# A change to a kernel

A Trainium2 kernel in Tile. Each change is traced through the code before it is run; then its result is given, and at the end why.

## The inputs

From the reference program:

~~~python
D_MODEL = 1024
BATCH = 1
SEQ = 256
DEPTH = 1
N_META = 16
HEAD_DIM = 64
ATTN_HEADS = (D_MODEL // 2) // HEAD_DIM
KV_HEADS = 2
GQA_GROUP = ATTN_HEADS // KV_HEADS
ATTN_WIDTH = ATTN_HEADS * HEAD_DIM
KV_WIDTH = KV_HEADS * HEAD_DIM
LRU_WIDTH = D_MODEL // 2
LRU_BLOCKS = 8
LRU_BLOCK = LRU_WIDTH // LRU_BLOCKS
LRU_C = 8.0
CONV_WIDTH = 4
WINDOW = 128
BLOCK = 128
PAD = BLOCK - N_META
MIX_WIDTH = ATTN_WIDTH + LRU_WIDTH
IN_WIDTH = ATTN_WIDTH + 2 * KV_WIDTH + 2 * LRU_WIDTH
D_FF = 4 * D_MODEL
EPS = 1e-6
NEG = -1e30
HEAD_DIM_2 = 128
N_HEADS_MOBA = 8
N_HEADS_GDN = 8
MOBA_WIDTH = N_HEADS_MOBA * HEAD_DIM_2
GDN_WIDTH = N_HEADS_GDN * HEAD_DIM_2
MOBA_BLOCK = 256
MOBA_TOPK = 3
MOBA_Q_CHUNK = 32
GDN_CHUNK = 64
ROPE_THETA = 10000.0
D_FF_2 = -(-8 * D_MODEL // (3 * 256)) * 256
PLE_DIM = 256
IN_SIZES = (MOBA_WIDTH, MOBA_WIDTH, MOBA_WIDTH, 3 * GDN_WIDTH, GDN_WIDTH,
            N_HEADS_GDN, N_HEADS_GDN, D_MODEL, D_MODEL)
IN_WIDTH_2 = int(sum(IN_SIZES))
def setup_inputs(seed=0):
    out = dict(first_inputs(seed))
    for name, value in second_inputs(seed + 1).items():
        if name != "x":
            out[name + "_2"] = value
    return out
def setup_inputs(seed=0):
    import zlib
    import numpy as np
    out = dict(_drawn_inputs(seed))
    spreads = {}
    factors = {'b_a': 30.738, 'b_x': 8.0, 'attn_sinks': 8.0}
    for name, (base, spread) in spreads.items():
        noise = np.random.default_rng([zlib.crc32(name.encode()), seed]).standard_normal(out[name].shape)
        drawn = base * np.exp(spread * noise) if base else spread * noise
        out[name] = __import__('jax').numpy.asarray(drawn.astype(out[name].dtype))
    for name, factor in factors.items():
        out[name] = (out[name] * factor).astype(out[name].dtype)
    return out
~~~

## The kernel

This version passes the check below. Parts that the changes do not touch are left out, as marked.

~~~python
from contextlib import ExitStack
import numpy as np
import concourse.bass as bass
from concourse import mybir
from concourse._compat import with_exitstack
F32 = mybir.dt.float32
F32R = mybir.dt.float32r
BF16 = mybir.dt.bfloat16
AF = mybir.ActivationFunctionType
ALU = mybir.AluOpType
AX = mybir.AxisListType
PSUM = bass.MemoryType.PSUM
P = 128
D = 1024
KD = D // P
T = 256
NM = 16
GW = 544
TM = T + NM
EPS = 1e-6
NEG = -1e30
NW, NR, NG, TAIL = 9, 3, 38, 5
HOP, AHEAD, SLACK, LEAD, URGENT = 0.2, 1.2, 0.0, 1.4, 2
ADD, SUB, MUL, MAX = ALU.add, ALU.subtract, ALU.mult, ALU.max
CST = {}
_off = 0
for _n, _w in (("mask_a", 144), ("mask_b", 256), ("mask_c", 256), ("mle", 128), ("mgt", 128),
               ("lvl", 3 * 128), ("nsl", 128), ("bd", 128), ("eye", 16), ("tri", 128), ("cos", 256), ("sin", 256)):
    CST[_n] = (_off, _w)
    _off += _w
NCST = _off
VEC = {}
_off = 0
for _n, _w in (("conv_w", 16), ("conv_b", 4), ("b_a", 4), ("b_x", 4), ("lam", 4), ("conv2", 96), ("gdn", 1)):
    VEC[_n] = (_off, _w)
    _off += _w
NVEC = _off
ROWS = {"g_pre_mix": 0, "g_post_mix": 1, "g_pre_ffn": 2, "g_post_ffn": 3, "ln_pre_mix": 4,
        "ln_post_mix": 5, "ln_pre_ffn": 6, "ln_post_ffn": 7, "ln_ple": 8}
WARM, KEEP = 8, (1, 1)
FIRST = "x0 x1 x2 x3 k0 k1 q0 q1 y0 y1"
MIXED = "01234567"
ORDER = "0 1 ga 2 3 pa z gb"
SAME = dict(act=0.1, dve=0.12, pool=0.1, pe=0.0, dma=0.0)
class Clock:
    def __init__(self):
        self.now = dict.fromkeys(("act", "dve", "pool", "pe", "dma"), 0.0)
        self.done, self.read, self.by = {}, {}, {}
        self.bank, self.user = {}, {}
    def of(self, *tiles):
        return max((self.done.get(t.tensor.name, 0.0) for t in tiles), default=0.0)
    def step(self, eng, cost, outs, ins):
        t = self.now[eng]
        for n in ins:
            t = max(t, self.done.get(n, 0.0) + (HOP if self.by.get(n) != eng else SAME[eng]))
            if n in self.bank:
                t = max(t, self.bank[n] if self.user.get(n) != eng else 0.0)
        for n in outs:
            if n in self.bank:
                t = max(t, self.read.get(n, 0.0), self.done.get(n, 0.0) if self.by.get(n) != eng else 0.0)
        end = t + cost
        self.now[eng] = end - 2.0 if eng == "dma" else end
        for n in ins:
            self.read[n] = max(self.read.get(n, 0.0), end)
            if n in self.bank:
                self.bank[n], self.user[n] = end, eng
        for n in outs:
            self.done[n], self.by[n] = end, eng
class Soon(tuple):
    pass
class Timed:
    def __init__(self, clock, eng, name):
        self.clock, self.eng, self.name = clock, eng, name
    def __getattr__(self, op):
        call = getattr(self.eng, op)
        def f(*args, **kw):
            r = call(*args, **kw)
            aps = [(k, x) for k, x in list(enumerate(args)) + list(kw.items()) if hasattr(x, "tensor")]
            outs = [x.tensor.name for k, x in aps if k in (0, "out", "accum_out")]
            ins = [x.tensor.name for k, x in aps if k not in (0, "out", "accum_out")]
            o = args[0] if args else kw["out"]
            n = o.free_size()
            if "dma" in op:
                self.clock.step("dma", 2.0 + 3.1e-6 * n * o.partition_size() * 4, outs, ins)
                return r
            if self.name == "pe":
                if op == "transpose":
                    cost = 0.11
                elif kw["rhs"].dtype == F32R:
                    cost = max(0.104, 0.422e-3 * n)
                else:
                    cost = max(0.207, 1.69e-3 * n)
            elif self.name == "act":
                cost = 0.06 + 0.833e-3 * n + (0.093 if "accum_out" in kw else 0.0)
            elif self.name == "dve":
                m = max(x.free_size() for k, x in aps)
                cost = 0.07 + 1.04e-3 * m + (0.06 if op == "scalar_tensor_tensor" else 0.0)
            else:
                cost = 0.46 if kw.get("op") == ALU.pow else 0.09 + 2.1e-3 * n
            self.clock.step(self.name, cost, outs, ins)
            return r
        return f
@with_exitstack
def griffin_then_moba_gdn_kernel(ctx: ExitStack, tc, a, out):
    nc = tc.nc
    clk = Clock()
    act, dve, pool, pe, dma = (Timed(clk, e, n) for e, n in (
        (nc.scalar, "act"), (nc.vector, "dve"), (nc.gpsimd, "pool"), (nc.tensor, "pe"), (nc.sync, "dma")))
    cp = ctx.enter_context(tc.tile_pool(name="cp", bufs=1))
    wp = ctx.enter_context(tc.tile_pool(name="wp", bufs=NW))
    hp = ctx.enter_context(tc.tile_pool(name="hp", bufs=1))
    pp = ctx.enter_context(tc.tile_pool(name="pp", bufs=8, space=PSUM))
    dp = ctx.enter_context(tc.tile_pool(name="dp", bufs=1, space=bass.MemoryType.DRAM))
    ctx.enter_context(tc.manual_schedule())
    def pt():
        t = pp.tile([P, 512], F32, tag="ps", name="ps")
        clk.bank[t.tensor.name] = 0.0
        return t
    def gt(n=512, dt=F32, nm="g"):
        return hp.tile([P, GW], dt, tag="g", name=nm, bufs=NG)[:, :n]
    def gr(nm="gr"):
        return [gt(dt=F32R, nm=nm) for _ in range(2)]
    def small(nm, shape, bufs=1):
        return hp.tile(list(shape), F32, tag=nm, name=nm, bufs=bufs)
    def a3(ap, n):
        return ap.rearrange("p (a b) -> p a b", a=n)
    def bc4(ap, n=4):
        return ap.unsqueeze(1).to_broadcast([P, n, ap.shape[1]])
    def bcr(ap, n, w=P):
        return ap.unsqueeze(2).to_broadcast([P, n, w])
    def blk(j):
        return slice(j * P, (j + 1) * P)
    def sub(tiles, k):
        if k // 2 >= len(tiles) or tiles[k // 2] is None:
            return None
        return [x[:, (k % 2) * T:(k % 2 + 1) * T] for x in tiles[k // 2]]
    def mm(o, l, r, start=True, stop=True):
        pe.matmul(o, lhsT=l, rhs=r, start=start, stop=stop)
    def mm3(o, l, r, start, stop):
        mm(o, l[0], r[0], start, False)
        mm(o, l[0], r[1], False, False)
        mm(o, l[1], r[0], False, stop)
    def hilo(src, hi, lo, eng=None):
        act.activation(hi, src, AF.Copy)
        (eng or dve).tensor_tensor(lo, src, hi.bitcast(F32), op=SUB)
    def tr4(src):
        ps = pt()
        for j in range(4):
            pe.transpose(ps[:, blk(j)], src[:, blk(j)], ident)
        return ps
    ident = cp.tile([P, P], F32, name="ident")
    cst = cp.tile([P, NCST], F32, name="cst")
    vec = cp.tile([P, NVEC], F32, name="vec")
    bcv = cp.tile([P, 24], F32, name="bcv")
    mhalf = cp.tile([P, 8], F32, name="mhalf")
    ones = cp.tile([P, 1], F32, name="ones")
    def C(n, i=0, w=None):
        o, full = CST[n]
        return cst[:, o + i:o + i + (full if w is None else w)]
    def V(n, i, w=1):
        o, _ = VEC[n]
        return vec[:, o + i:o + i + w]
    jobs, posts, sides = [], [], []
    END = object()
    pos = dict(dma=0, prep=0, base=0, use=0, free=0)
    flat, raws, wts, half, extras, lows = [], {}, {}, [], {}, []
    def job(srcs, fn):
        jobs.append((srcs, fn))
    def weight_dma():
        i = pos["dma"]
        if i < len(flat):
            raws[i] = wp.tile([P, D], F32, tag="raw", name="raw", bufs=NR)
            clk.now["dma"] = max([clk.now["dma"]] + lows[i - NR:i - NR + 1] * (i >= NR))
            dma.dma_start(raws[i], flat[i])
            pos["dma"] += 1
            if i in extras:
                extras[i]()
    def low_eng(i, j):
        return pool if (i, j) in ((0, 0), (1, 0), (1, 1)) else dve
    def prep():
        i = pos["prep"]
        if not half:
            assert i < pos["free"] + NW
            while pos["dma"] <= i:
                weight_dma()
            half[:] = [wp.tile([P, D], F32R, tag=n, name=n) for n in ("whi", "wlo")]
            hilo(*[x[:, 0:512] for x in [raws[i]] + half], low_eng(i, 0))
            return
        hilo(*[x[:, 512:D] for x in [raws.pop(i)] + half], low_eng(i, 1))
        lows.append(clk.of(half[1]))
        wts[i] = tuple(half)
        half.clear()
        pos["prep"] += 1
        while pos["dma"] < min(len(flat), pos["prep"] + NR):
            weight_dma()
    def arrival():
        return clk.of(raws[pos["prep"]]) if pos["prep"] in raws else 1e9
    def prefetch():
        while pos["prep"] < min(len(flat), pos["free"] + NW) and (
                pos["prep"] < pos["use"] + URGENT or
                max(clk.now["act"], clk.now["dve"], arrival()) < clk.now["pe"] + AHEAD):
            prep()
    def weight(j):
        i = pos["base"] + j
        pos["use"] = max(pos["use"], i + 1)
        while pos["prep"] <= i:
            prep()
        return wts[i]
    def free(j):
        pos["free"] = pos["base"] + j
        for i in [i for i in wts if i < pos["free"]]:
            del wts[i]
    def advance(s):
        y = next(s[1], END)
        if y is END:
            sides.remove(s)
        else:
            s[0] = () if y is None else y if isinstance(y, (tuple, list)) else (y,)
        return y is not END and y is not None
    def side(g, first=False):
        s = [(), g]
        sides.insert(0 if first else len(sides), s)
        advance(s)
    def tick(weights=True):
        for fn in posts[:]:
            posts.remove(fn)
            fn()
        for s in sides[:]:
            while s in sides and clk.of(*s[0]) + HOP <= clk.now["pe"] + (LEAD if isinstance(s[0], Soon) else SLACK):
                if not advance(s):
                    break
        if weights:
            prefetch()
    def idle():
        for fn in posts[:]:
            posts.remove(fn)
            fn()
        ts = [clk.of(*s[0]) + HOP for s in sides]
        if ts:
            i = ts.index(min(ts))
            clk.now["pe"] = max(clk.now["pe"], ts[i])
            advance(sides[i])
        prefetch()
    def run():
        for srcs, _ in jobs:
            flat.extend(srcs)
        for srcs, fn in jobs:
            if pos["base"]:
                tick()
            fn()
            free(len(srcs))
            pos["base"] += len(srcs)
        while posts or sides:
            idle()
    def kview(w, n):
        return [[x[:, i * (D // n):(i + 1) * (D // n)] for i in range(n)] for x in w]
    def gain(n, scale=None, eng=dma):
        t = [gt(nm="gain") for _ in range(2)]
        for j in range(2):
            eng.dma_start(t[j], a["rows"][ROWS[n], j * 512:(j + 1) * 512].partition_broadcast(P))
            if scale is not None:
                pool.tensor_scalar(t[j], t[j], scale, None, op0=MUL)
        return t
    def pow_mhalf(dst, ss, scale, eps, eng):
        r, c = ss.shape
        ms = small("ms", (P, 8), 8)
        eng.tensor_scalar(ms[:r, :c], ss, scale, eps, op0=MUL, op1=ADD)
        pool.tensor_tensor(dst, ms[:r, :c], mhalf[:r, :c], op=ALU.pow)
    def sq_half(ss, j, src):
        r = src.shape[0]
        junk = hp.tile([P, 512], BF16, tag="junk", name="junk", bufs=2)
        act.activation(junk[:r], src, AF.Square, scale=1.0 / 32, accum_out=ss[:r, j:j + 1])
    def rstd(ss, r, eps):
        ms = small("ms", (P, 8), 8)
        dve.scalar_tensor_tensor(ms[:r, 0:1], in0=ss[:r, 0:1], scalar=eps, in1=ss[:r, 1:2], op0=ADD, op1=ADD)
        pool.tensor_tensor(ms[:r, 1:2], ms[:r, 0:1], mhalf[:r, 0:1], op=ALU.pow)
        return ms[:r, 1:2]
    def norm_of(hv, eps=EPS):
        ss = small("ss", (P, 2), 8)
        for j in range(2):
            sq_half(ss, j, hv[j])
        return rstd(ss, hv[0].shape[0], eps)
    def now(g):
        for _ in g:
            pass
    def u_T(us, dst, col):
        r = us[0].shape[0]
        for j in range(2):
            yield us[j]
            ps = a3(pt(), 4)
            for k in range(4):
                pe.transpose(ps[:, k, :r], us[j][:, blk(k)], ident[:r, :r])
            hilo(ps[:, :, :r], dst[0][:, 4 * j:4 * j + 4, col:col + r], dst[1][:, 4 * j:4 * j + 4, col:col + r])
    def uT_tiles():
        return [hp.tile([P, KD, TM], F32R, tag=f"uT{i}", name=f"uT{i}") for i in range(2)]
    def ucol(u, c0, n):
        return lambda k: [x[:, k, c0:c0 + n] for x in u]
    def ws_pair(src, rhs, post):
        st = {}
        def fn(m):
            if m == 0:
                st["ps"] = pt()
            w = kview(weight(0), KD)
            for k in range(KD):
                mm3(st["ps"][:, m * T:(m + 1) * T], [x[k] for x in w], when(lambda: rhs(k)), k == 0, k == KD - 1)
                if k % 2:
                    tick()
            if m == 1:
                posts.append(lambda: post(st["ps"]))
        for m in range(2):
            job([src[m]], lambda m=m: fn(m))
    def ws_one(src, rhs, n, post):
        def fn():
            ps = pt()
            w = kview(weight(0), KD)
            for k in range(KD):
                mm3(ps[:, :n], [x[k] for x in w], rhs()(k), k == 0, k == KD - 1)
                if k % 2:
                    tick()
            posts.append(lambda: post(ps))
        job([src], fn)
    def tok_mm(ps, t, kk, w, u, cols=slice(0, 512)):
        w = kview(w, 2)
        for k in range(2):
            mm3(ps[t][:, 0:cols.stop - cols.start], [x[:, 2 * kk + k, blk(t)] for x in u], [x[k][:, cols] for x in w],
                kk == 0 and k == 0, kk == 3 and k == 1)
            tick()
    def tok_group(src, u, post):
        st = {}
        def fn(kk):
            if kk == 0:
                st["ps"] = [pt(), pt()]
            for t in range(2):
                tok_mm(st["ps"], t, kk, weight(0), u())
                if kk == 3:
                    posts.append(lambda t=t: post(st["ps"], t))
        for kk in range(4):
            job([src[kk]], lambda kk=kk: fn(kk))
    def tok_split(groups, after=None, cut=()):
# ... lines 340 to 342 left out
            def part(g, t, ks):
                u = U.get("next") or U["u"]
                for kk in ks:
                    c = 0
                    for x, n in zip(ps[g][t], widths[g]):
                        cols = slice(c, c + n)
                        tok_mm({t: x}, t, kk, weight(4 * g + kk), u, cols)
                        if kk == 3:
                            posts.append(lambda x=x, cols=cols: groups[g][1]({t: x}, t, *([cols] if cut else [])))
                        c += n
# ... lines 353 to 368 left out
    def when(u):
        while u() is None:
            idle()
        return u()
    def ko1(acc, w, u, j, t, first, last):
        mm3(acc[t][j], [x[:, blk(t)] for x in u], [x[j] for x in w], first, last)
    def ko(acc, src, u, first):
        def fn():
            if first:
                acc[:] = [[pt(), pt()] for t in range(2)]
            w = kview(weight(0), 2)
            for t in range(2):
                for j in range(2):
                    ko1(acc, w, when(u), j, t, first, False)
                    tick()
        job([src], fn)
# ... lines 385 to 401 left out
    def chain_norm(g1, hv, eps, g2, dst, raw_T=False):
# ... lines 403 to 431 left out
        return chain
    def softplus(dst, src, n):
        e = small("sp_e", (P, 16))[:, :n]
        act.activation(e, src, AF.Abs)
        act.activation(e, e, AF.Exp, scale=-1.0)
# ... lines 437 to 447 left out
        pool.tensor_scalar(s, src, 0.0, None, op0=MAX)
        pool.tensor_tensor(dst, s, p, op=ADD)
    def softmax4(parts, scale, sink, norm):
        mx = small("s_m", (P, 4), 4)
        sm = small("s_r", (P, 8), 4)
        for i, (s, src, mask, red) in enumerate(parts):
# ... lines 454 to 473 left out
    hh = [hp.tile([P, D], F32, name=f"h{t}") for t in range(2)]
    h = [[x[:, 0:512], x[:, 512:1024]] for x in hh]
    e_d = dp.tile([P, 2048], F32, name="e_d")
    praw = gt()
    wab = [gt() for i in range(2)]
    U = {}
    G = {}
    xmt = wp.tile([P, D], F32, tag="whi", name="xmt")
# ... lines 482 to 484 left out
    xg = wp.tile([P, D], F32, tag="wlo", name="xg")
# ... lines 486 to 495 left out
    def lru_consts():
        dve.tensor_scalar(hb, V("b_a", 0, 8), 0.5, None, op0=MUL)
        dve.tensor_scalar(nl, V("lam", 0, 4), -1.0, None, op0=MUL)
        softplus(spl, nl, 4)
        pool.tensor_scalar(c4[:, 0:4], spl, -4.0, None, op0=MUL)
        pool.tensor_scalar(c4[:, 4:8], spl, 4.0, None, op0=MUL)
    def x_dma():
        dma.dma_start(hh[1], a["x"][P:T, :])
    def vec_dma():
        dma.dma_start(vec, a["vec"])
    def attn_dma():
        dma.dma_start(bcv, a["bc"].partition_broadcast(P))
        dma.dma_start(cst[:, :400], a["cst"][:, :400])
    def cst_dma():
        dma.dma_start(cst[:, 400:], a["cst"][:, 400:])
    extras.update({0: x_dma, 1: vec_dma, 3: lambda: dma.dma_start(wab[0], a["wab"][0]), 4: lambda: dma.dma_start(wab[1], a["wab"][1]),
                   7: attn_dma, 20: cst_dma})
    def start():
# ... lines 514 to 518 left out
        for _ in range(WARM):
            mm(gps[0][:, 0:P], warm, warm)
        for j in range(2):
            mm(gps[j], warm, xg[:, j * 512:(j + 1) * 512])
        def keep(n):
            for _ in range(n):
                mm(accs[1][1][:, 0:P], warm, warm)
        def square(hv):
            ss = small("ss", (P, 2), 8)
            for j in range(2):
                sq_half(ss, j, hv[j])
            return ss
        def scaled(hv, rs, j0=0):
            r = hv[0].shape[0]
            us = [gt(nm="u")[:r] for x in hv]
            for j, x in enumerate(hv):
                dve.scalar_tensor_tensor(us[j], in0=x, scalar=rs, in1=gps[j0 + j][:r], op0=MUL, op1=MUL)
            return us
        def ple(c, j, ts=(0, 1)):
            w = kview(wts.get(pos["base"] + c) or half, 2)
            for t in ts:
                ko1(accs, w, [x[:, c * T:(c + 1) * T] for x in pT], j, t, c == 0, c == 1)
        ss0 = square(h[0])
        rs0 = rstd(ss0, P, EPS)
        pT = gr()
        hilo(praw, *pT)
        ssm = square(xm)
        us0 = scaled(h[0], rs0)
# ... lines 547 to 553 left out
        keep(KEEP[1])
        now(t0)
        ss1 = square(h[1])
        usm = scaled(xm[:1], rsm)
# ... lines 558 to 563 left out
        us1 = scaled(h[1], rs1)
        now(u_T(usm, u, 0))
        now(u_T(us1, u, NM + P))
        ple(1, 0)
        prep()
        prep()
        ple(1, 1)
        def spill():
            lru_consts()
            for t in range(2):
                for j in range(2):
                    yield
                    ev = gt(nm="ev")
                    act.activation(ev, accs[t][j], AF.Copy)
                    k = 2 * t + j
                    dma.dma_start(e_d[:, k * 512:(k + 1) * 512], ev)
        side(spill())
    job([a["wple"][0], a["wple"][1]], start)
    w1 = a["w1in"]
    S1 = dict(q=[], kv=[], mix=[None] * 4, lru=[], conv=[])
    def uc(c0, n):
        return lambda k: [x[:, k, c0:c0 + n] for x in U["u"]]
    def kv_post(c, ps):
        t = gt(TM)
        act.activation(t, ps[:, :TM], AF.Copy)
        S1["kv"].append(t)
        if c == 1:
            side(v_tok(t))
    def v_tok(vT):
        yield vT
        ps = pt()
        pe.transpose(ps[:NM, 0:P], vT[:, 0:NM], ident)
        for t in range(2):
            pe.transpose(ps[:, blk(1 + t)], vT[:, NM + t * P:NM + (t + 1) * P], ident)
        vtok = S1["vtok"] = a3(gt(3 * P), 3)
        dve.tensor_copy(vtok[:NM, 0, :], ps[:NM, 0:P])
        dve.tensor_copy(vtok[:, 1:3, :], a3(ps[:, P:3 * P], 2))
    def attn(j):
        qt, kT = S1["q"][j], S1["kv"][0]
        yield qt, kT
        pss = [pt(), pt()]
        for t in range(2):
            for b in range(2):
                r = slice(64 * b, 64 * b + 64)
                c, c0 = (slice(0, 144), 0) if t == 0 else (slice(144, 400), NM)
                mm(pss[b][:, c], qt[r, blk(t)], kT[r, c0:c0 + c.stop - c.start])
        sink = bcv[:, j:j + 5:4].unsqueeze(2).to_broadcast([P, 2, 2])
        s = [gt(400), gt(400)]
# ... lines 612 to 617 left out
        for b in range(2):
# ... lines 619 to 621 left out
            for kt in range(2):
                pe.transpose(ps[1][:, blk(2 * b + kt)], p1[:, blk(kt)], ident)
        act.activation(pT_[0][:, 0:T], ps[0][:, 0:T], AF.Copy)
        act.activation(pT_[0][:NM, T:], ps[0][:NM, T:], AF.Copy)
        act.activation(pT_[1], ps[1], AF.Copy)
        while "vtok" not in S1:
            yield
        vtok = S1["vtok"]
        yield [vtok] + pT_
        po = pt()
        for b in range(2):
            r = slice(64 * b, 64 * b + 64)
            def pv(i, k, n=P):
                return pT_[i][:n, blk(k)]
            mm(po[r, 0:P], vtok[:NM, 0, r], pv(0, 2 + b, NM), True, False)
            mm(po[r, 0:P], vtok[:, 1, r], pv(0, b), False, True)
            mm(po[r, P:T], vtok[:, 1, r], pv(1, 2 * b), True, False)
            mm(po[r, P:T], vtok[:, 2, r], pv(1, 2 * b + 1), False, True)
        if S1["mix"][j // 2] is None:
            S1["mix"][j // 2] = gr("mixT")
        hilo(po[:, :T], *sub(S1["mix"], j))
    def q_post(c, ps):
        x = gt()
        act.activation(x, ps, AF.Copy)
        S1["q"] += [x[:, 0:T], x[:, T:2 * T]]
        for m in range(2):
            side(attn(2 * c + m))
    def xr_post(j, ps):
        c, m = divmod(j, 2)
        if m == 0:
            S1["lru"].append(dict(xc=gt(GW), at=gt(GW), m2=gt(GW), th=[gt(GW), gt(GW)]))
        L = S1["lru"][c]
        cols = slice(m * TM, (m + 1) * TM)
        x = L["xc"][:, cols]
        act.activation(x, ps[:, :TM], AF.Identity, scale=V("conv_w", 12 + j), bias=V("conv_b", j))
        for s in (1, 2, 3):
            dve.scalar_tensor_tensor(x[:, s:], in0=ps[:, :TM - s], scalar=V("conv_w", 4 * (3 - s) + j),
                                     in1=x[:, s:], op0=MUL, op1=ADD)
        side(lru_gates(L, j, cols))
    def lru_gates(L, j, cols):
        yield L["xc"]
        pg = []
        for i in range(2):
            pg.append(pt())
            mm(pg[i][:, :TM], wab[i][:, blk(j)], L["xc"][:, cols])
        for i in range(2):
            act.activation(L["th"][i][:, cols], pg[i][:, :TM], AF.Tanh, scale=0.5, bias=hb[:, 4 * i + j:4 * i + j + 1])
        act.activation(L["at"][:, cols], L["th"][0][:, cols], AF.Exp, scale=c4[:, j:j + 1], bias=c4[:, j:j + 1])
        act.activation(L["th"][0][:, cols], L["th"][0][:, cols], AF.Tanh, scale=c4[:, 4 + j:5 + j],
                       bias=c4[:, 4 + j:5 + j])
        if j % 2 == 0:
            return
# ... lines 674 to 678 left out
        if j == 1:
            return
        yield [X["m2"] for X in S1["lru"]]
        for X in S1["lru"]:
            act.activation(X["m2"], X["m2"], AF.Sqrt, scale=0.0625)
        yield [X["m2"] for X in S1["lru"]]
        for X in S1["lru"]:
            pool.tensor_tensor(X["xc"], X["xc"], X["m2"], op=MUL)
            for m in range(2):
# ... lines 688 to 690 left out
    def yr_post(c, ps):
        y, y2 = gt(), gt()
        act.activation(y, ps, AF.Copy)
        act.activation(y2, ps, AF.Square)
        side(rec(c, y, y2))
    def rec(c, y, y2):
        yield y2
        dve.tensor_scalar(y2, y2, 0.044715, 1.0, op0=MUL, op1=ADD)
        pool.tensor_tensor(y2, y2, y, op=MUL)
        yield y2
        act.activation(y2, y2, AF.Tanh, scale=float(np.sqrt(2.0 / np.pi)))
        yield y2
        dve.scalar_tensor_tensor(y, in0=y2, scalar=1.0, in1=y, op0=ADD, op1=MUL)
        while "done" not in S1["lru"][c]:
            yield
        yield S1["lru"][c]["m2"]
        pool.tensor_tensor(a3(y, 2), a3(y, 2), a3(S1["lru"][c]["m2"], 2)[:, :, NM:], op=MUL)
        yield y
        t = gr("mixT")
        hilo(y, *t)
        S1["mix"][2 + c] = t
    for part in FIRST.split():
        c = int(part[1])
        if part[0] == "x":
            ws_one(w1[c], lambda: uc(0, TM), TM, lambda ps, c=c: xr_post(c, ps))
        elif part[0] == "k":
            ws_one(w1[4 + c], lambda: uc(0, TM), TM, lambda ps, c=c: kv_post(c, ps))
        elif part[0] == "q":
            ws_pair(w1[6 + 2 * c:8 + 2 * c], uc(NM, T), lambda ps, c=c: q_post(c, ps))
        else:
            ws_pair(w1[10 + 2 * c:12 + 2 * c], uc(NM, T), lambda ps, c=c: yr_post(c, ps))
    def gains(*names):
        def load():
            for key, n in names:
                new = gain(n)
                if key in G:
                    G[key][:] = new
                else:
                    G[key] = new
        return load
    def new_u():
        if "next" not in U:
            U["next"] = uT_tiles()
        return U["next"]
    def boundary_chain(eps):
        g1, g2 = [None, None], [None, None]
        return g1, g2, chain_norm(g1, h, eps, g2, new_u)
    def kouter(src, us, chain, load):
        acc = []
        n = len(us)
        for c in range(n - TAIL):
            ko(acc, src[c], us[c], c == 0)
            if c == 0:
                posts_at(load)
        ko_tail(acc, [src[c] for c in range(n - TAIL, n)], us[n - TAIL:], chain)
    def posts_at(fn):
        srcs, body = jobs[-1]
        def wrapped():
            posts.append(fn)
            body()
        jobs[-1] = (srcs, wrapped)
    def load_gains(pairs_):
        def load():
            for dst, n in pairs_:
                dst[:] = gain(n)
        return load
    g1, g2, ch = boundary_chain(EPS)
    kouter([a["w1out"][int(c)] for c in MIXED], [lambda c=int(c): sub(S1["mix"], c) for c in MIXED], ch,
           load_gains([(g1, "g_post_mix"), (g2, "g_pre_ffn")]))
    def hm4(t, r, hms):
        ps = tr4(r)
        for c in range(2):
            hilo(a3(ps[:, c * T:(c + 1) * T], 2), *[a3(x, 2)[:, :, blk(t)] for x in hms[c]])
    def ffn(n, first, up, down, chain, load):
        acc = []
        hms = [None] * n
        first(hms)
        def u_of(k):
            return lambda: sub(hms, k)
        done = 0
        nd = 2 * n
        for c in range(2, n + 1):
            if c < n:
                up(c, hms)
            if c == 4:
                posts_at(load)
            while done < min(2 * c if c > 2 else 2, nd - TAIL) and done < 2 * (c - 1) + (0 if c < n else 2):
                ko(acc, down[done], u_of(done), done == 0)
                done += 1
# ... lines 780 to 783 left out
    def hm_of(r, c, hms):
        t = gr("hm")
        hilo(r, *t)
        hms[c] = t
    def first1(hms):
        def post(ps, t):
            if t == 0:
                hms[0], hms[1] = gr("hm"), gr("hm")
            x = gt()
            act.activation(x, ps[t], AF.Relu)
            dve.tensor_tensor(x, x, x, op=MUL)
            def g_():
                yield x
                hm4(t, x, hms)
            side(g_())
        tok_split([(a["ff1t"][0], post)])
    def up1(c, hms):
        def post(ps):
            r = gt()
            act.activation(r, ps, AF.Relu)
            dve.tensor_tensor(r, r, r, op=MUL)
            hm_of(r, c, hms)
        ws_pair(a["ff1"][2 * c:2 * c + 2], uc(0, T), post)
    g1, g2, ch = boundary_chain(EPS)
    ffn(16, first1, up1, a["ff2"], ch, load_gains([(g1, "g_post_ffn"), (g2, "ln_pre_mix")]))
    beta, hbeta, gl, xx, eg, es = (small(n, (P, 2, 8)) for n in ("beta", "hbeta", "gl", "xx", "eg", "es"))
    glr = [hp.tile([P, 2, 8], F32R, name=f"glr{i}") for i in range(2)]
    mle = hp.tile([P, P], F32R, name="mle")
    nbe, ea, hgn = small("nbe", (P, 8)), small("ea", (P, 8)), small("hgn", (P, 1))
    def f2(ap):
        return ap.rearrange("p a b -> p (a b)")
    def gdn_gates():
        raw = gt(P)
        act.dma_start(raw, a["wba"])
        yield raw
        wba = [x[:, :P] for x in gr()]
        hilo(raw, *wba)
        yield wba
        ps = pt()
        for k in range(KD):
            mm3(ps[:16, 0:T], [x[:, 16 * k:16 * k + 16] for x in wba], uc(0, T)(k), k == 0, k == KD - 1)
        ba = gt()
        act.activation(ba[:16, 0:T], ps[:16, 0:T], AF.Copy)
        yield ba
        ps = pt()
        for t in range(2):
            pe.transpose(ps[:, t * 16:(t + 1) * 16], ba[:16, blk(t)], ident[:16, :16])
        for t in range(2):
            act.activation(hbeta[:, t, :], ps[:, t * 16:t * 16 + 8], AF.Tanh, scale=0.5)
            dve.tensor_tensor(xx[:, t, :], ps[:, t * 16 + 8:t * 16 + 16], bcv[:, 16:24], op=ADD)
        act.activation(ea, bcv[:, 8:16], AF.Exp)
        dve.tensor_scalar(beta, hbeta, 0.5, 0.5, op0=MUL, op1=ADD)
        dve.tensor_scalar(hbeta, hbeta, 0.25, 0.25, op0=MUL, op1=ADD)
# ... lines 837 to 840 left out
        for t in range(2):
            dve.scalar_tensor_tensor(gl[:, t, :], in0=gl[:, t, :], scalar=-1.0, in1=ea, op0=MUL, op1=MUL)
        hilo(f2(gl), f2(glr[0]), f2(glr[1]))
        act.activation(mle, C("mle"), AF.Copy)
        yield gl
        ps = pt()
        mm(ps[:, 0:16], C("mle"), f2(gl))
        mm(ps[:, 16:32], C("mgt"), f2(gl))
        act.activation(f2(eg), ps[:, 0:16], AF.Exp)
        act.activation(f2(es), ps[:, 16:32], AF.Exp)
        dve.scalar_tensor_tensor(nbe, in0=beta[:, 1, :], scalar=-1.0, in1=eg[:, 1, :], op0=MUL, op1=MUL)
    def rope_half(ps, t, dst):
        x = a3(ps[t], 4)
        dve.tensor_tensor(a3(dst, 4), x, bc4(C("cos", t * P, P)), op=MUL)
        tmp = gt()
        for i in range(2):
            dve.tensor_tensor(a3(tmp, 4)[:, :, 64 * i:64 * i + 64], x[:, :, 64 - 64 * i:128 - 64 * i],
                              bc4(C("sin", t * P + 64 * i, 64)), op=MUL)
        pool.tensor_tensor(dst, dst, tmp, op=ADD)
    def moba2(q, k, v, i, dst):
        yield q + k
        c = [blk(2 * i + b) for b in range(2)]
        qk = []
        for src in (q, k):
            ps = pt()
            for b in range(2):
                for t in range(2):
                    pe.transpose(ps[:, blk(2 * b + t)], src[t][:, c[b]], ident)
            x = gt()
            act.activation(x, ps, AF.Copy)
            qk.append(x)
        yield qk
        pss = [pt(), pt()]
        for t in range(2):
            n = (t + 1) * P
            for b in range(2):
                mm(pss[t][:, b * n:(b + 1) * n], qk[0][:, blk(2 * b + t)], qk[1][:, b * T:b * T + n])
        s = [gt(T), gt()]
        pr = [s[t][:, b * n:(b + 1) * n] for t, n in ((0, P), (1, T)) for b in range(2)]
# ... lines 880 to 887 left out
        pT_ = [gt(), gt()]
        act.activation(pT_[0][:, 0:T], ps[0][:, 0:T], AF.Copy)
        act.activation(pT_[1], ps[1], AF.Copy)
        yield pT_ + v
        po = pt()
        for b in range(2):
            mm(po[:, b * T:b * T + P], v[0][:, c[b]], pT_[0][:, blk(b)])
            for kt in range(2):
                mm(po[:, b * T + P:(b + 1) * T], v[kt][:, c[b]], pT_[1][:, blk(2 * b + kt)], kt == 0, kt == 1)
        t = gr("yaT")
        hilo(po, *t)
        dst.append(t)
    S2 = dict(ya=[], yb=[None] * 4, ma=[], gz=[], tgb=[], mg=[], qkv=[{}, {}], f=[None] * 4)
    def tok_post(n, i, ps, t):
        x = S2["qkv"][i].setdefault(n, [None, None])
        x[t] = gt()
        if n == "v":
            act.activation(x[t], ps[t], AF.Copy)
        else:
            rope_half(ps, t, x[t])
        if n == "v" and t == 1:
            grp = [S2["qkv"][i][m] for m in "qkv"]
            for j in range(2):
                side(moba2(*grp, j, S2["ya"]))
            S2["qkv"][i] = None
    def tok_args(n, i):
        return a["w2" + n][i], lambda ps, t: tok_post(n, i, ps, t)
    tok_split([tok_args("q", 0), tok_args("k", 0)], lambda: side(gdn_gates()))
    for n, i in (("v", 0), ("q", 1), ("k", 1), ("v", 1)):
        tok_group(tok_args(n, i)[0], lambda: U["u"], tok_args(n, i)[1])
    def tanh_post(lst):
        def post(ps):
            t = gt()
            act.activation(t, ps, AF.Tanh, scale=0.5)
            lst.append(t)
        return post
    def pa_post(c):
        def post(ps):
            dve.scalar_tensor_tensor(S2["ma"][c], in0=S2["ma"][c], scalar=1.0, in1=ps, op0=ADD, op1=MUL)
        return post
    def z_post(ps):
        th = gt()
        act.activation(th, ps, AF.Tanh, scale=0.5)
        dve.scalar_tensor_tensor(th, in0=th, scalar=1.0, in1=ps, op0=ADD, op1=MUL)
        S2["gz"].append(th)
    def pb_post(c):
        def post(ps):
            tg = S2["tgb"][c]
            dve.scalar_tensor_tensor(tg, in0=tg, scalar=1.0, in1=ps, op0=ADD, op1=MUL)
            pool.tensor_tensor(tg, tg, S2["ma"][c], op=ADD)
            def g_():
                yield tg
                t = gr("mgT")
                hilo(tg, *t)
                S2["mg"].append(t)
            side(g_())
        return post
    def qkv_post(p, q):
        def post(ps):
            f = S2["f"][p] or dict(heads=(2 * p, 2 * p + 1))
            S2["f"][p] = f
            xc = gt()
            for m in range(2):
                col = 4 * (q * 8 + f["heads"][m])
                o = m * T
                act.activation(xc[:, o:o + T], ps[:, o:o + T], AF.Copy, scale=V("conv2", col + 3))
                for s in (1, 2, 3):
                    dve.scalar_tensor_tensor(xc[:, o + s:o + T], in0=ps[:, o:o + T - s],
                                             scalar=V("conv2", col + 3 - s), in1=xc[:, o + s:o + T],
                                             op0=MUL, op1=ADD)
            th = gt()
            def g_():
                yield xc
                act.activation(th, xc, AF.Tanh, scale=0.5)
                yield th
                dve.scalar_tensor_tensor(xc, in0=th, scalar=1.0, in1=xc, op0=ADD, op1=MUL)
                f["qkv"[q] + "2"] = xc
                if q == 0:
                    gm = f["gm"] = gr("gm")
                    h0 = f["heads"][0]
                    for i in range(2):
                        c = glr[i][:, :, h0:h0 + 2].rearrange("p t h -> p h t").unsqueeze(3)
                        pool.tensor_tensor(gm[i].rearrange("p (h t n) -> p h t n", h=2, t=2),
                                           c.to_broadcast([P, 2, 2, P]),
                                           C("mgt").unsqueeze(1).unsqueeze(1).to_broadcast([P, 2, 2, P]), op=MUL)
                    f["sq"] = gt()
                    yield xc
                    act.activation(f["sq"], xc, AF.Square)
                if q == 2:
                    side(gdn(f, p))
            side(g_())
        return post
    def flat_rows(sc):
        return sc.rearrange("(j b) (r c) -> (b r) j c", j=4, r=16)
    def gdn(f, p):
        heads, q2, k2, v2 = f["heads"], f["q2"], f["k2"], f["v2"]
        sq = f.pop("sq")
        gm = f.pop("gm")
        yield sq, k2
        st, rqk, aq = small("st", (P, 8), 2), small("rqk", (P, 8), 2), small("aq", (P, 4), 4)
        ss = pt()
        for j in range(4):
            mm(ss[:, j:j + 1], sq[:, blk(j)], ones)
        kt = tr4(k2)
        dve.tensor_copy(st[:, 0:4], ss[:, 0:4])
        for j in range(4):
            act.activation(sq[:, blk(j)], kt[:, blk(j)], AF.Square, accum_out=st[:, 4 + j:5 + j])
        yield st
        pow_mhalf(rqk, st, 1.0, 4e-6, dve)
        yield gm
        pd = pt()
        for i in range(2):
            mm(pd, mle, gm[i], i == 0, i == 1)
        dec = gt()
        act.activation(dec, pd, AF.Exp)
        del gm
        yield rqk
        kn = k2
        dve.tensor_tensor(a3(kn, 4), a3(kt, 4), bcr(rqk[:, 4:8], 4), op=MUL)
        dve.tensor_scalar(aq, rqk[:, 0:4], float(P) ** -0.5, None, op0=MUL)
        yield kn
        knT = gt()
        act.activation(knT, tr4(kn), AF.Copy)
        ps = tr4(v2)
        vb = v2
        for i in range(2):
            dve.tensor_tensor(a3(vb[:, i * T:(i + 1) * T], 2), a3(ps[:, i * T:(i + 1) * T], 2),
                              bcr(hbeta[:, :, heads[i]], 2), op=MUL)
        yield knT, dec
        A = gt()
        pg = pt()
        for j in range(4):
            mm(pg[:, blk(j)], knT[:, blk(j)], knT[:, blk(j)])
        for j in range(4):
            dve.scalar_tensor_tensor(A[:, blk(j)], in0=pg[:, blk(j)],
                                     scalar=beta[:, j % 2, heads[j // 2]:heads[j // 2] + 1],
                                     in1=dec[:, blk(j)], op0=MUL, op1=MUL)
        pg = pt()
        for j in range(4):
            mm(pg[:, blk(j)], q2[:, blk(j)], knT[:, blk(j)])
        at = dec
        dve.tensor_tensor(at, pg, dec, op=MUL)
        def level(lv):
            m = gt()
            pool.tensor_tensor(a3(m, 4), a3(A, 4), bc4(C("lvl", lv * P, P)), op=MUL)
            return m
        sc = [dp.tile([32, T], F32, name=f"sc{p}{i}") for i in range(2)]
        X, Y, W = gt(), gt(), gt()
# ... lines 1036 to 1044 left out
        atT = gt()
        act.activation(atT, tr4(at), AF.Copy)
        yield w
        w = w.rearrange("p (r c) -> p r c", r=16)
# ... lines 1049 to 1064 left out
        for lv in range(3):
            if lv:
                M, ahead = ahead, level(2) if lv == 1 else None
            yield Y
            if lv == 1:
                dve.transpose(X, Y)
            elif lv == 2:
                dve.tensor_copy(X, tr4(Y))
            yield M
            pq = pt()
            for j in range(4):
                mm(pq[:, blk(j)], M[:, blk(j)], Y[:, blk(j)])
            Q = gt()
            act.activation(Q, pq, AF.Copy)
            yield X, Q
            py = pt()
            for j in range(4):
                mm(py[:, blk(j)], X[:, blk(j)], Q[:, blk(j)])
            dve.tensor_tensor(Y, Y, py, op=SUB)
        del W, w, cmp
        del A, M, ahead, X, Q, sq, at, dec, kn
        yield Y, vb
        vn, ks = gt(), gt()
        pv = pt()
        for i in range(2):
            mm(pv[:, blk(i)], Y[:, blk(2 * i)], vb[:, blk(2 * i)])
        for i in range(2):
            pe.transpose(pv[:, blk(2 + i)], knT[:, blk(2 * i)], ident)
        act.activation(a3(vn, 4)[:, 0::2, :], a3(pv[:, 0:T], 2), AF.Copy)
        dve.tensor_tensor(a3(ks[:, 0:T], 2), a3(pv[:, T:], 2), bcr(es[:, 0, heads[0]:heads[0] + 2], 2), op=MUL)
        yield ks, vn
        pS = pt()
        for i in range(2):
            mm(pS[:, blk(i)], ks[:, blk(i)], vn[:, blk(2 * i)])
        S = ks[:, T:2 * T]
        act.activation(S, pS[:, 0:T], AF.Copy)
        yield S
        pr = pt()
        for i in range(2):
            mm(pr[:, blk(i)], knT[:, blk(2 * i + 1)], S[:, blk(i)])
        for i in range(2):
            mm(pr[:, blk(2 + i)], q2[:, blk(2 * i + 1)], S[:, blk(i)])
        R = gt()
        for i in range(2):
# ... lines 1109 to 1117 left out
        po = pt()
# ... lines 1119 to 1142 left out
        hilo(gz, *t)
    def pairs_of(src, rhs, post, cs=range(4)):
        for c in cs:
            ws_pair(src[2 * c:2 * c + 2], rhs, post(c))
    def qkv_jobs(p):
        for q in range(3):
            ws_pair(a["w2qkv"][6 * p + 2 * q:6 * p + 2 * q + 2], uc(0, T), qkv_post(p, q))
# ... lines 1150 to 1161 left out
    g1, g2, ch = boundary_chain(4 * EPS)
# ... lines 1163 to 1166 left out
        def post_g(ps, t):
            x = gt()
            act.activation(x, ps[t], AF.Tanh, scale=0.5)
            dve.scalar_tensor_tensor(x, in0=x, scalar=1.0, in1=ps[t], op0=ADD, op1=MUL)
            st[t] = x
        def post_u(ps, t):
            if t == 0:
                hms[0], hms[1] = gr("hm"), gr("hm")
            dve.tensor_tensor(st[t], st[t], ps[t], op=MUL)
            def g_():
                yield st[t]
                hm4(t, st[t], hms)
            side(g_())
        tok_split([(a["ffgt"][0], post_g), (a["ffut"][0], post_u)])
    def up2(c, hms):
        st = {}
        def post_g(ps):
            r = st["r"] = gt()
            act.activation(r, ps, AF.Tanh, scale=0.5)
            dve.scalar_tensor_tensor(r, in0=r, scalar=1.0, in1=ps, op0=ADD, op1=MUL)
        def post_u(ps):
            r = st["r"]
            dve.tensor_tensor(r, r, ps, op=MUL)
            hm_of(r, c, hms)
        ws_pair(a["ffg"][2 * c:2 * c + 2], uc(0, T), post_g)
        ws_pair(a["ffu"][2 * c:2 * c + 2], uc(0, T), post_u)
    g1 = [None, None]
    E = []
# ... lines 1195 to 1197 left out
        def g_():
            for t in range(2):
                ev = [gt(nm="e") for j in range(2)]
                for j in range(2):
                    k = 2 * t + j
                    dma.dma_start(ev[j], e_d[:, k * 512:(k + 1) * 512])
                yield ev
                rs = norm_of(ev)
                yield rs
                for j in range(2):
                    dve.scalar_tensor_tensor(ev[j], in0=ev[j], scalar=rs, in1=g[j], op0=MUL, op1=MUL)
                E.append(ev)
        side(g_())
    ffn(11, first2, up2, a["ffdown"], chain_norm(g1, h, 4 * EPS, None, new_u, True), load_e)
    def fin(j):
        def post(ps, t, c):
            r = gt()[:, c]
            act.activation(r, ps[t][:, 0:c.stop - c.start], AF.Tanh, scale=0.5)
            dve.scalar_tensor_tensor(r, in0=r, scalar=1.0, in1=E[t][j][:, c], op0=ADD, op1=MUL)
            (dve if t else pool).tensor_tensor(r, r, h[t][j][:, c], op=ADD)
            dma.dma_start(out[blk(t), j * 512 + c.start:j * 512 + c.stop], r)
        return post
    tok_split([(a["wpg"][j], fin(j)) for j in range(2)], cut=([512], [256, 256]))
    run()
def _ws(w):
    k, n = w.shape
    return np.ascontiguousarray(
        w.reshape(k // P, P, n // P, P).transpose(2, 1, 0, 3)).reshape(n // P, P, k)
def _ko(w):
    return np.ascontiguousarray(w.reshape(w.shape[0] // P, P, w.shape[1]))
def _tok(w):
    k, n = w.shape
    return np.ascontiguousarray(
        w.reshape(4, 2, P, n // 512, 512).transpose(3, 0, 2, 1, 4)).reshape(n // 512, 4, P, 1024)
# ... lines 1232 to 1287 left out
    def cols(v, n):
        return v.reshape(-1, n, P).transpose(2, 0, 1).reshape(P, -1)
# ... lines 1290 to 1299 left out
def kernel(**inputs):
# ... lines 1301 to 1304 left out
    arrays, aps = {}, {}
    for name, arr in layout(inputs).items():
        arrays["in_" + name] = arr
        aps[name] = nc.dram_tensor("in_" + name, arr.shape, F32, kind="ExternalInput").ap()
    out = nc.dram_tensor("out_0", (T, D), F32, kind="ExternalOutput").ap()
# ... lines 1310 to 1314 left out
~~~

## The check

Each version is built for the chip and then run in the instruction-level simulator with its race detector on. The run must end, and the outputs must be finite and agree with the reference within bounds. A version can fail by a data race, a semaphore race, a deadlock, NaN or inf, wrong values, a read of memory that it has not written, or a refusal by the build. The simulator fills memory that was never written with NaN and refuses most reads of bytes that still belong to an earlier tile. Tile gives a tile its slot at its first write; tiles of one tag take their slots in the order in which the code first writes them, while other ready work may be reordered; a deadlock over slots is found when the kernel is built.

## Change 1, to the kernel above

~~~diff
--- before.py
+++ after.py
@@ -38,6 +38,7 @@
 ROWS = {"g_pre_mix": 0, "g_post_mix": 1, "g_pre_ffn": 2, "g_post_ffn": 3, "ln_pre_mix": 4,
         "ln_post_mix": 5, "ln_pre_ffn": 6, "ln_post_ffn": 7, "ln_ple": 8}
 WARM, KEEP = 8, (1, 1)
+DHI, PLO = 0.0, 1.0
 FIRST = "x0 x1 x2 x3 k0 k1 q0 q1 y0 y1"
 MIXED = "01234567"
 ORDER = "0 1 ga 2 3 pa z gb"
@@ -91,12 +92,17 @@
                 else:
                     cost = max(0.207, 1.69e-3 * n)
             elif self.name == "act":
-                cost = 0.06 + 0.833e-3 * n + (0.093 if "accum_out" in kw else 0.0)
+                extra = sum(hasattr(kw.get(k), "tensor") for k in ("accum_out", "scale", "bias"))
+                cost = (0.051 if ins[0] in self.clock.bank else 0.093) + 0.833e-3 * n + 0.093 * extra
             elif self.name == "dve":
                 m = max(x.free_size() for k, x in aps)
-                cost = 0.07 + 1.04e-3 * m + (0.06 if op == "scalar_tensor_tensor" else 0.0)
+                cost = 0.07 + (0.52e-3 if op == "tensor_copy" and ins[0] not in self.clock.bank else 1.04e-3) * m
+            elif kw.get("op") == ALU.pow:
+                cost = 0.3 + 0.165 * n
+            elif op == "tensor_scalar":
+                cost = 0.175 + 3.33e-3 * n + 0.09 * (len(aps) - 2)
             else:
-                cost = 0.46 if kw.get("op") == ALU.pow else 0.09 + 2.1e-3 * n
+                cost = 0.15 + 2.1e-3 * n
             self.clock.step(self.name, cost, outs, ins)
             return r
         return f
@@ -131,7 +137,7 @@
     def blk(j):
         return slice(j * P, (j + 1) * P)
     def sub(tiles, k):
-        if k // 2 >= len(tiles) or tiles[k // 2] is None:
+        if isinstance(tiles, list) and (k // 2 >= len(tiles) or tiles[k // 2] is None):
             return None
         return [x[:, (k % 2) * T:(k % 2 + 1) * T] for x in tiles[k // 2]]
     def mm(o, l, r, start=True, stop=True):
@@ -175,8 +181,16 @@
             pos["dma"] += 1
             if i in extras:
                 extras[i]()
-    def low_eng(i, j):
-        return pool if (i, j) in ((0, 0), (1, 0), (1, 1)) else dve
+    def split(i, j, src, hi, lo):
+        if i < 2:
+            return hilo(src, hi, lo, dve if (i, j) == (0, 1) else pool)
+        t = {e: max(clk.now[e], clk.of(src)) for e in ("act", "dve", "pool")}
+        if t["dve"] + DHI < t["act"]:
+            dve.tensor_copy(hi, src)
+        else:
+            act.activation(hi, src, AF.Copy)
+        t = {e: max(clk.now[e], clk.of(hi)) for e in ("act", "dve", "pool")}
+        (pool if t["pool"] + PLO < t["dve"] else dve).tensor_tensor(lo, src, hi.bitcast(F32), op=SUB)
     def prep():
         i = pos["prep"]
         if not half:
@@ -184,9 +198,9 @@
             while pos["dma"] <= i:
                 weight_dma()
             half[:] = [wp.tile([P, D], F32R, tag=n, name=n) for n in ("whi", "wlo")]
-            hilo(*[x[:, 0:512] for x in [raws[i]] + half], low_eng(i, 0))
+            split(i, 0, *[x[:, 0:512] for x in [raws[i]] + half])
             return
-        hilo(*[x[:, 512:D] for x in [raws.pop(i)] + half], low_eng(i, 1))
+        split(i, 1, *[x[:, 512:D] for x in [raws.pop(i)] + half])
         lows.append(clk.of(half[1]))
         wts[i] = tuple(half)
         half.clear()
@@ -580,7 +594,7 @@
         side(spill())
     job([a["wple"][0], a["wple"][1]], start)
     w1 = a["w1in"]
-    S1 = dict(q=[], kv=[], mix=[None] * 4, lru=[], conv=[])
+    S1 = dict(q=[], kv=[], mix=[None] * 8, att={}, lru=[], conv=[])
     def uc(c0, n):
         return lambda k: [x[:, k, c0:c0 + n] for x in U["u"]]
     def kv_post(c, ps):
@@ -637,9 +651,10 @@
             mm(po[r, 0:P], vtok[:, 1, r], pv(0, b), False, True)
             mm(po[r, P:T], vtok[:, 1, r], pv(1, 2 * b), True, False)
             mm(po[r, P:T], vtok[:, 2, r], pv(1, 2 * b + 1), False, True)
-        if S1["mix"][j // 2] is None:
-            S1["mix"][j // 2] = gr("mixT")
-        hilo(po[:, :T], *sub(S1["mix"], j))
+        if j // 2 not in S1["att"]:
+            S1["att"][j // 2] = gr("mixT")
+        S1["mix"][j] = sub(S1["att"], j)
+        hilo(po[:, :T], *S1["mix"][j])
     def q_post(c, ps):
         x = gt()
         act.activation(x, ps, AF.Copy)
@@ -708,7 +723,8 @@
         yield y
         t = gr("mixT")
         hilo(y, *t)
-        S1["mix"][2 + c] = t
+        for m in range(2):
+            S1["mix"][4 + 2 * c + m] = [x[:, m * T:(m + 1) * T] for x in t]
     for part in FIRST.split():
         c = int(part[1])
         if part[0] == "x":
@@ -755,7 +771,7 @@
                 dst[:] = gain(n)
         return load
     g1, g2, ch = boundary_chain(EPS)
-    kouter([a["w1out"][int(c)] for c in MIXED], [lambda c=int(c): sub(S1["mix"], c) for c in MIXED], ch,
+    kouter([a["w1out"][int(c)] for c in MIXED], [lambda c=int(c): S1["mix"][c] for c in MIXED], ch,
            load_gains([(g1, "g_post_mix"), (g2, "g_pre_ffn")]))
     def hm4(t, r, hms):
         ps = tr4(r)
@@ -963,7 +979,7 @@
                 dve.scalar_tensor_tensor(xc, in0=th, scalar=1.0, in1=xc, op0=ADD, op1=MUL)
                 f["qkv"[q] + "2"] = xc
                 if q == 0:
-                    gm = f["gm"] = gr("gm")
+                    gm = gr("gm")
                     h0 = f["heads"][0]
                     for i in range(2):
                         c = glr[i][:, :, h0:h0 + 2].rearrange("p t h -> p h t").unsqueeze(3)
@@ -973,6 +989,12 @@
                     f["sq"] = gt()
                     yield xc
                     act.activation(f["sq"], xc, AF.Square)
+                    yield gm
+                    pd = pt()
+                    for i in range(2):
+                        mm(pd, mle, gm[i], i == 0, i == 1)
+                    f["dec"] = gt()
+                    act.activation(f["dec"], pd, AF.Exp)
                 if q == 2:
                     side(gdn(f, p))
             side(g_())
@@ -982,7 +1004,7 @@
     def gdn(f, p):
         heads, q2, k2, v2 = f["heads"], f["q2"], f["k2"], f["v2"]
         sq = f.pop("sq")
-        gm = f.pop("gm")
+        dec = f.pop("dec")
         yield sq, k2
         st, rqk, aq = small("st", (P, 8), 2), small("rqk", (P, 8), 2), small("aq", (P, 4), 4)
         ss = pt()
@@ -994,13 +1016,6 @@
             act.activation(sq[:, blk(j)], kt[:, blk(j)], AF.Square, accum_out=st[:, 4 + j:5 + j])
         yield st
         pow_mhalf(rqk, st, 1.0, 4e-6, dve)
-        yield gm
-        pd = pt()
-        for i in range(2):
-            mm(pd, mle, gm[i], i == 0, i == 1)
-        dec = gt()
-        act.activation(dec, pd, AF.Exp)
-        del gm
         yield rqk
         kn = k2
         dve.tensor_tensor(a3(kn, 4), a3(kt, 4), bcr(rqk[:, 4:8], 4), op=MUL)
~~~

### Trace

1. The diff, in order.
- `DHI, PLO`: two new constants.
- `Timed` costs: only the Python clock's numbers, which steer emission order. No buffer.
- `sub`: the None test now applies only to lists.
- `split` replaces `low_eng`: engines for the halves of `whi`/`wlo` (tags `whi`, `wlo`, 9 slots) from `raw` (3 slots).
- `prep`: calls `split` on columns 0:512 and 512:1024.
- `S1["mix"]`: 8 entries, plus a dict `att`.
- `attn`, `rec`: fill `mix[j]` and `mix[4 + 2 * c + m]`.
- `kouter`: reads `S1["mix"][c]`.
- `qkv_post`: `gm` becomes local; `pd` (a PSUM bank) and `f["dec"]` (tag `g`) are produced there.
- `gdn`: pops `dec`; its `gm`/`pd`/`dec` block goes.

2. Do the new cost lines raise while the kernel is traced? For `act`, `ins[0]` needs an input. `act.activation(hi, src, AF.Copy)` has position 1 as an AP, so `ins` is never empty. `act.dma_start` returns earlier through `if "dma" in op`. For DVE, `ins[0]` is evaluated only after `op == "tensor_copy"`, which has a source. `kw.get(k)` may be None or a float, and `hasattr(None, "tensor")` is False. Pool `tensor_scalar` takes `len(aps) - 2`, a plain number. These lines emit nothing.

3. `split`, first trips. For i=0, j=0: `(i, j) == (0, 1)` is false, so pool makes `lo`; for (0,1) DVE; for (1,0) and (1,1) pool. That is the old table exactly. For a middle weight, say i=40: if the DVE clock is lower, `dve.tensor_copy(hi, src)` writes F32R from F32 in SBUF, [128, 512]. Is this legal, and does it leave a usable high part? DVE already writes F32R tiles through `(eng or dve).tensor_tensor(lo, ...)`, so the engine and destination type are not new; the Trainium skill describes a cast as a DVE copy form. The Trainium skill does not say how F32R rounds. `lo` is then computed from whatever bits `hi` holds, `src - hi.bitcast(F32)`, so the pair sums to the source. If no rounding occurred, precision would fall back to what the multiplier keeps; a residual uncertainty, not a shown fault.

4. Can `lo` read `hi` before it is written when the engines differ? `hi` is written by act or DVE and read by DVE or pool. Tile tracks both as accesses of one tile and places the waits, also on one engine. The Trainium skill's VectorE page warns that the pipeline drain does not make a same-engine read after write safe; the DVE copy followed by a DVE subtract therefore needs a semaphore wait, and Tile, which generates every semaphore from the access history, supplies it. GpSimd touches only SBUF here (`raw`, `whi`, `wlo`), never PSUM. The DVE copy can also take the port pair shared with GpSimd, which only makes one engine wait.

5. Weight slots: `assert i < pos["free"] + NW` and the loop bounds in `prefetch` and `weight_dma` are untouched. For i=3 the `raw` tile reuses a slot of weight 0; the DMA is emitted after `prep` has popped weight 0 and written both its halves, since `pos["dma"] < pos["prep"] + NR` holds only then. The last weights stop at `len(flat)`. The number of tiles alive is unchanged whichever engine does the split, so no slot cycle comes from here.

6. `mix`. `attn(j)` runs for j = `2 * c + m`, 0 to 3. For j=0, `0 not in S1["att"]`, so `gr("mixT")`; `sub(att, 0)` skips the list test and slices 0:256. For j=1 the same pair gives 256:512. For j=3, `att[1]`, 256:512. If j=1 arrives before j=0, it makes the pair, and j=0 reuses it. `S1["mix"][j]` is set one line before `hilo`, with no yield between, so no job can see it before the write is emitted. The old check passed on the existence of the pair; the new one passes per half.

7. `rec`: c=0 fills 4 and 5, c=1 fills 6 and 7, with slices m=0 and m=1. The old `sub(mix, 4 + 2c + m)` gave tile `mix[2 + c]`, half m: the same bytes. `MIXED = "01234567"` indexes 0 to 7 in a list of 8. A missing entry is None, and `when` calls `idle`, which advances the earliest side; the attention and `rec` sides remain in `sides` until they deliver. No printed reader uses `S1["mix"]` in the old four-entry form; parts of `attn` and `ko_tail` are left out.

8. `qkv_post`, q=0. After `yield th`, `gm` is made and pool writes both halves; `f["sq"]` is written after `yield xc`; after `yield gm`, `mm(pd, mle, gm[i], i == 0, i == 1)` twice, then Exp to `f["dec"]`. Is `mle` written before? `gdn_gates` emits `hilo(... glr ...)` and `act.activation(mle, C("mle"), AF.Copy)` in one stretch without a yield, and `gm` already reads `glr`; so wherever `glr` has been written, `mle` has too. Tile orders PE behind both. The accumulation group starts with `start=True`, in its own bank, with both matmuls adjacent: the opening flag clears that bank only.

9. Does `f.pop("dec")` in `gdn` find the key? `gdn` starts from the q=2 generator, and `side` advances it at once, so the pop occurs with q=2's last step. The q=0 generator now passes two more yields after `sq` is made. Numbers: pool writes cost `0.15 + 2.1e-3 * 512` = 1.23 each, 2.45 for both. One `ws_pair` has 2×8×3 matmuls at 0.422e-3×256 = 0.108, about 5.2. So q=2's post comes about 10.4 after q=0's on the PE clock, and q=2 also waits for its own `xc` and `th`. `tick` visits sides in list order, q=0 first, and continues with `while`. The block that writes `f["dec"]` is therefore emitted well before q=2's last step unless the pool clock runs some 8 ahead of the PE clock. For these weights pool gets `lo` work only where `t["pool"] + PLO < t["dve"]`, so a pool whose clock is past DVE's is not loaded further by weights. A KeyError needs an unusual backlog; the schedule's left-out lines after `qkv_jobs` do not allow an exact clock.

10. Slots for the moved block. Tag `g`: formerly two `gm` tiles lived until `gdn`; now they end at `pd` and one `dec` lives on, a net fall. `gm` ends at its last read, the `pd` matmuls, so the removed `del gm` has no lost duty. PSUM: `pd` is taken beside one `ws_pair` bank and what an older `gdn` holds; its only reader, the Exp, is emitted directly after. In `gdn`, `kt` is still read after `yield rqk`, now with no allocation of `pd` between, so its span carries one bank less. `dec` in `gdn` is read under `yield knT, dec`, then becomes `at`, and `del ... at, dec` still names a bound variable. `yield rqk` stays, and `pow_mhalf` precedes it.

11. Removed waits: only `yield gm` left `gdn`, and it reappears before the moved matmuls. The yields pace emission; correctness of reads rests on Tile's dependencies in program order.

12. Weighing. No certain fault was found. The riskiest new access is `f.pop("dec")`, covered by `yield gm` sitting in the earlier side with roughly 10 of PE time before q=2 ends. Behind it come the DVE rounding to F32R and a slot cycle from the reordered emission, neither shown by the code. The forecast is a pass.

Verdict before the run: it passes the check (chance of passing: 84 in 100).

### Result

The version passed the check.

## Why change 1 passed

A near version read memory that it had not written, or went out of bounds:

~~~text
RuntimeError: Attempt to read data for sbuf tensor mixT_962 (id: 155) accessed memory that's potentially conflicting with
  - u_197 (line 124, id: 61)
~~~

From that version to this one (the hunks that bear on the fault; 8 others are left out):

~~~diff
--- before.py
+++ after.py
@@ -136,5 +138,5 @@
         return slice(j * P, (j + 1) * P)
     def sub(tiles, k):
-        if k // 2 >= len(tiles) or tiles[k // 2] is None:
+        if isinstance(tiles, list) and (k // 2 >= len(tiles) or tiles[k // 2] is None):
             return None
         return [x[:, (k % 2) * T:(k % 2 + 1) * T] for x in tiles[k // 2]]
@@ -585,5 +595,5 @@
     job([a["wple"][0], a["wple"][1]], start)
     w1 = a["w1in"]
-    S1 = dict(q=[], kv=[], mix=[None] * 4, lru=[], conv=[])
+    S1 = dict(q=[], kv=[], mix=[None] * 8, att={}, lru=[], conv=[])
     def uc(c0, n):
         return lambda k: [x[:, k, c0:c0 + n] for x in U["u"]]
@@ -642,7 +652,8 @@
             mm(po[r, P:T], vtok[:, 1, r], pv(1, 2 * b), True, False)
             mm(po[r, P:T], vtok[:, 2, r], pv(1, 2 * b + 1), False, True)
-        if S1["mix"][j // 2] is None:
-            S1["mix"][j // 2] = gr("mixT")
-        hilo(po[:, :T], *sub(S1["mix"], j))
+        if j // 2 not in S1["att"]:
+            S1["att"][j // 2] = gr("mixT")
+        S1["mix"][j] = sub(S1["att"], j)
+        hilo(po[:, :T], *S1["mix"][j])
     def q_post(c, ps):
         x = gt()
@@ -713,5 +724,6 @@
         t = gr("mixT")
         hilo(y, *t)
-        S1["mix"][2 + c] = t
+        for m in range(2):
+            S1["mix"][4 + 2 * c + m] = [x[:, m * T:(m + 1) * T] for x in t]
     for part in FIRST.split():
         c = int(part[1])
@@ -760,5 +772,5 @@
         return load
     g1, g2, ch = boundary_chain(EPS)
-    kouter([a["w1out"][int(c)] for c in MIXED], [lambda c=int(c): sub(S1["mix"], c) for c in MIXED], ch,
+    kouter([a["w1out"][int(c)] for c in MIXED], [lambda c=int(c): S1["mix"][c] for c in MIXED], ch,
            load_gains([(g1, "g_post_mix"), (g2, "g_pre_ffn")]))
     def hm4(t, r, hms):
~~~

The place most likely to break is the `w1out` loop reading a half of a `mixT` pair before its `hilo` is emitted. `when` waits only for a source that is not None.

In the near version `S1["mix"][j // 2] = gr("mixT")` fills one entry for two halves. After the first of `attn(2c)` and `attn(2c + 1)` to arrive, `sub(S1["mix"], k)` returns slices for both, the unwritten one included. Its message names a read of `mixT_962` whose bytes still conflict with `u_197`. Both come from `gt`, so they share tag `g`. The `rec` pair is published only after `hilo(y, *t)` has covered all of it, so an `attn` pair is the likely one; which half is not printed.

Here `S1["mix"][j] = sub(S1["att"], j)` stands directly before `hilo(po[:, :T], *S1["mix"][j])`, with no yield between, and `lambda c=int(c): S1["mix"][c]` stays None until then. `when` keeps calling `idle`.

The kernel before change 1 has the paired test too. There only its emission order, steered by the older clock costs, likely brought both halves in time.

The deciding rule, from the code, is that where only the None test holds the reader back, a half must be published only with its write emitted before the reader can run. That unwritten bytes are refused comes from the check's statement and the message.

On a chip. No chip run of this version is shown, and a pass in the simulator leaves that open.

The trace in hindsight. The forecast was right. Step 6 decided it: no yield separates `S1["mix"][j]` from `hilo`, and "The old check passed on the existence of the pair; the new one passes per half." It did not follow that old check to a read of stale bytes, which is what the near run met.



Recounted: 48 matmuls at 0.108 give about 5.2, and two pool writes at 1.225 give 2.45.

Step 12 ranked `f.pop("dec")` riskiest. Step 9 left it to an estimate without an exact clock, and the run settles that no KeyError arises on the emitted order. The F32R rounding doubt of step 3 is settled only within the simulator's bounds. Steps 7 and 9 rested partly on left-out lines.

To carry over. Where emission order follows a Python cost model and a reader polls for a tile that several producers fill in parts, check that the value polled becomes non-None per part, or once all parts are covered, with the write of the part read emitted before the reader can run. A change to the cost model alone can expose a test that covers the whole tile.
